# A change to a kernel

A Trainium2 kernel in raw Bass. Each change is traced through the code before it is run; then its result is given, and at the end why.

## The inputs

From the reference program:

~~~python
D_MODEL = 2048
BATCH = 1
SEQ = 512
DEPTH = 1
DEC_BATCH = 8
DEC_SEQ = 1
PAST_LEN = 1024
PAGE_SIZE = 128
MIX_WIDTH = D_MODEL
C_CONV = MIX_WIDTH // 2
N_HEADS = 8
HEAD_DIM = (MIX_WIDTH - C_CONV) // N_HEADS
ATTN_W = N_HEADS * HEAD_DIM
CONV_W = 31
N_IDX_HEADS = 16
D_IDX = 64
TOPK_MAX = 256
D_FF = 4 * D_MODEL
ROPE_THETA = 10000.0
EPS = 1e-6
Q_BLOCK = 128
IN_SPLITS = (C_CONV, 2 * C_CONV, 2 * C_CONV + ATTN_W, 2 * C_CONV + 2 * ATTN_W,
             2 * C_CONV + 3 * ATTN_W, 2 * C_CONV + 3 * ATTN_W + N_IDX_HEADS * D_IDX,
             2 * C_CONV + 3 * ATTN_W + N_IDX_HEADS * D_IDX + D_IDX)
D_IN = 2 * C_CONV + 3 * ATTN_W + N_IDX_HEADS * D_IDX + D_IDX + N_IDX_HEADS
kernel_name = 'hymba_conformer_dsa_step'
F32 = jnp.float32
_drawn_inputs = setup_inputs
def setup_inputs(seed: int = 0) -> dict:
    key = jax.random.key(seed)
    ks = iter(jax.random.split(key, 32))
    def nrm(shape, scale):
        return jax.random.normal(next(ks), shape, F32) * scale
    n_pages = PAST_LEN // PAGE_SIZE
    n_used = DEC_BATCH * n_pages
    n_pool = n_used + n_used // 4
    x_prompt = nrm((BATCH, SEQ, D_MODEL), 1.0)
    x_sample = nrm((DEC_BATCH, DEC_SEQ, D_MODEL), 1.0)
    cache_k = nrm((DEPTH, n_pool, PAGE_SIZE, N_HEADS, HEAD_DIM), 1.0)
    cache_v = nrm((DEPTH, n_pool, PAGE_SIZE, N_HEADS, HEAD_DIM), 1.0)
    cache_kidx = nrm((DEPTH, n_pool, PAGE_SIZE, D_IDX), 1.0)
    state_conv = nrm((DEPTH, DEC_BATCH, CONV_W - 1, C_CONV), 0.5)
    page_table = jax.random.permutation(next(ks), n_pool)[:n_used].reshape(DEC_BATCH, n_pages).astype(jnp.int32)
    c_prompt = nrm((BATCH, D_MODEL), 1.0)
    c_sample = nrm((DEC_BATCH, D_MODEL), 1.0)
    return {
        'x_prompt': x_prompt,
        'x_sample': x_sample,
        'cache_k': cache_k,
        'cache_v': cache_v,
        'cache_kidx': cache_kidx,
        'state_conv': state_conv,
        'page_table': page_table,
        'c_prompt': c_prompt,
        'c_sample': c_sample,
        'norm1_g': 1.0 + nrm((DEPTH, D_MODEL), 0.02),
        'w_ada': nrm((DEPTH, D_MODEL, 6 * D_MODEL), D_MODEL ** -0.5),
        'b_ada': nrm((DEPTH, 6 * D_MODEL), 0.02),
        'w_in': nrm((DEPTH, D_MODEL, D_IN), D_MODEL ** -0.5),
        'conv_w': nrm((DEPTH, CONV_W, C_CONV), CONV_W ** -0.5),
        'conv_b': nrm((DEPTH, C_CONV), 0.02),
        'conv_ln_g': 1.0 + nrm((DEPTH, C_CONV), 0.02),
        'conv_ln_b': nrm((DEPTH, C_CONV), 0.02),
        'w_out': nrm((DEPTH, MIX_WIDTH, D_MODEL), MIX_WIDTH ** -0.5),
        'norm2_g': 1.0 + nrm((DEPTH, D_MODEL), 0.02),
        'w_ff1': nrm((DEPTH, D_MODEL, D_FF), D_MODEL ** -0.5),
        'w_ff2': nrm((DEPTH, D_FF, D_MODEL), D_FF ** -0.5),
        'final_g': 1.0 + nrm((D_MODEL,), 0.02),
    }
def setup_inputs(seed=0):
    import zlib
    import numpy as np
    out = dict(_drawn_inputs(seed))
    spreads = {}
    factors = {'norm1_g': 2.83,
     'conv_b': 5.823,
     'conv_ln_g': 22.468,
     'conv_ln_b': 57.193,
     'norm2_g': 9.889,
     'final_g': 21.907}
    for name, (base, spread) in spreads.items():
        noise = np.random.default_rng([zlib.crc32(name.encode()), seed]).standard_normal(out[name].shape)
        drawn = base * np.exp(spread * noise) if base else spread * noise
        out[name] = __import__('jax').numpy.asarray(drawn.astype(out[name].dtype))
    for name, factor in factors.items():
        out[name] = (out[name] * factor).astype(out[name].dtype)
    return out
~~~

## The kernel

This version passes the check below. Parts that the changes do not touch are left out, as marked.

~~~python
import concourse.bass as bass
from concourse import mybir
F32 = mybir.dt.float32
F32R = mybir.dt.float32r
U32 = mybir.dt.uint32
I32 = mybir.dt.int32
ACT = mybir.ActivationFunctionType
ALU = mybir.AluOpType
AX = mybir.AxisListType.X
ds = bass.ds
P = 128
D = 2048
KT = D // P
NP = 512
NS = 8
N = NP + NS
# ... lines 17 to 22 left out
DI = 64
W = 31
PAST = 1024
PAGE = 128
PAGES = PAST // PAGE
# ... lines 28 to 43 left out
T_QI, T_MISC, T_Q, T_K, T_V, T_CONV, T_OUT, T_FF = 0, 8, 9, 17, 25, 33, 49, 65
# ... lines 45 to 49 left out
MISC_SKIP = P - DI - HI
ADA_FIRST = 14
ADA_OUT = KT // 2
ADA_GAP = 24 - ADA_FIRST - ADA_OUT
def build(nc, a, o):
    def at(name, shape, dt, offset):
        return nc.alloc_sbuf_tensor_at(name, shape, dt, offset=offset)
# ... lines 57 to 61 left out
    def region(start):
        here = [start]
        def put(name, shape, dt=F32):
            t = at(name, shape, dt, here[0])
            here[0] += size(shape)
            assert here[0] <= 229344, (name, here[0])
            return t
        put.here = here
        return put
    keep = region((nc.sbuf_base + 31) // 32 * 32)
    act_at = keep.here[0]
# ... lines 73 to 75 left out
    w_at = keep.here[0]
# ... lines 77 to 86 left out
    X = keep.here[0]
# ... lines 88 to 90 left out
    ada_lo = r0("ada_lo", [P, 2, 4 * 512], F32R)
    vrow = r0("vrow", [P, P])
    brow = r0("brow", [P, P])
    assert r0.here[0] <= act_at + 2 * 33280
    xtok = at("xtok", [P, 2, D], F32, X)
    s0 = region(X + 2 * 16640)
    xrow = s0("xrow", [NS, D])
# ... lines 98 to 104 stand in the diff
    xT = sx("xT", [P, KT, N])
    stat = region(sx.here[0])
    rstd = stat("rstd", [P, N])
    sq = stat("sq", [P, 2, N])
    cwrow = at("cwrow", [W, C], F32, stat.here[0])
    t1 = stat("t1", [P, 2, N])
    hs = stat("hs", [P, KT, NS])
    arow = stat("arow", [18, 512])
    csil = at("csil", [9, D], F32, XT)
    m0 = region(X)
    q = m0("q", [P, H, N])
    k = m0("k", [P, H, N])
    conv = m0("conv", [P, CT, N])
    qi = at("qi", [P, HI // 2, N], F32, X + 2 * 16640)
    sc = m0("sc", [P, 1280])
# ... lines 120 to 125 left out
    sm = at("sm", [H, TOPS + 1], F32, m0.here[0])
    sidx = m0("sidx", [NS, TOPS + 8])
    pq = m0("pq", [P, HI, NS])
    e0 = region(m0.here[0])
    iu = at("iu", [NS, 2, TOPS], U32, e0.here[0])
# ... lines 131 to 135 left out
    kvst = at("kvst", [P, 2, QT * P], F32, X + 2 * 16640)
    kvsts = at("kvsts", [NS, 2, P], F32, X + 2 * 16640 + 4096)
    kio = at("kio", [P, QT * DI + DI], F32, X)
    fi = at("fi", [NS, 4, TOPS], F32, e0.here[0])
# ... lines 140 to 142 left out
    qis = e0("qis", [DI, HI, NS])
# ... lines 144 to 147 left out
    ptab = e0("ptab", [NS, PAGES], I32)
    ptf = e0("ptf", [NS, PAGES])
# ... lines 150 to 152 left out
    l0 = region(m0.here[0])
# ... lines 154 to 163 left out
    ust = at("ust", [P, NS, W], F32, l0.here[0])
# ... lines 165 to 176 left out
    adl = at("adl", [P, 2, 4 * 512], F32, X + 16640)
    adl_hi = at("adl_hi", [P, 2, 4 * 512], F32R, X)
    adl_lo = at("adl_lo", [P, 2, 4 * 512], F32R, X + 2 * 16640)
    b_hi = at("b_hi", [P, FB, N], F32R, X)
    b_lo = at("b_lo", [P, FB, N], F32R, X + 16640)
# ... lines 182 to 186 left out
    ps = nc.alloc_psum_tensor("ps", [P, 8, 512], F32)
    xspill = nc.dram_tensor("xspill", [P, KT * N], F32).ap()
    def sem(name):
        return nc.alloc_semaphore(name)
    raw_landed = [sem(f"raw_landed{i}") for i in range(RAW)]
    ada_landed = [sem(f"ada_landed{i}") for i in range(4)]
    adl_landed = [sem("adl_landed0"), sem("adl_landed1")]
    hi_done, lo_done, split_used = sem("hi_done"), sem("lo_done"), sem("split_used")
    acc_done = sem("acc_done")
    free_dve, free_act = sem("free_dve"), sem("free_act")
    c_in, vec_in, ident_in, const_in, pt_in, xs_in = (
        sem("c_in"), sem("vec_in"), sem("ident_in"), sem("const_in"), sem("pt_in"), sem("xs_in"))
    x_in = [sem("x_in0"), sem("x_in1")]
    ones_set, silu_sig, silu_done = sem("ones_set"), sem("silu_sig"), sem("silu_done")
    c_tr, c_ready, vec_tr, vec_ready = sem("c_tr"), sem("c_ready"), sem("vec_tr"), sem("vec_ready")
    x_tr, x_copied_dve, x_copied_act = sem("x_tr"), sem("x_copied_dve"), sem("x_copied_act")
    ada_hi_done, ada_lo_done, ada_used, ada_row, ada_tr, mod_done = (
        sem("ada_hi_done"), sem("ada_lo_done"), sem("ada_used"), sem("ada_row"), sem("ada_tr"), sem("mod_done"))
    sq_done, sq_summed, var_mm, var_done, std_done, rstd_done = (
        sem("sq_done"), sem("sq_summed"), sem("var_mm"), sem("var_done"), sem("std_done"), sem("rstd_done"))
    t1_done, nhi_done, nlo_done, gain_done = sem("t1_done"), sem("nhi_done"), sem("nlo_done"), sem("gain_done")
    hs_done, hs_hi, spilled, reloaded = sem("hs_done"), sem("hs_hi"), sem("spilled"), sem("reloaded")
    swapped, ki_dup, wi_ready = sem("swapped"), sem("ki_dup"), sem("wi_ready")
    mt_tr, mt_dve, mt_act, kidx_stored = sem("mt_tr"), sem("mt_dve"), sem("mt_act"), sem("kidx_stored")
    isc_done, isc_relu, isc_added = sem("isc_done"), sem("isc_relu"), sem("isc_added")
    qis_set, pq_done, nw_mm, nw_done, kraw_in = (
        sem("qis_set"), sem("pq_done"), sem("nw_mm"), sem("nw_done"), sem("kraw_in"))
    kid_tr, kis_act, kis_dve, qisb_set, sdots, srelu, ssum, sadd = (
        sem("kid_tr"), sem("kis_act"), sem("kis_dve"), sem("qisb_set"), sem("sdots"), sem("srelu"), sem("ssum"), sem("sadd"))
    k_copied, kv_tr, kv_staged = sem("k_copied"), sem("kv_tr"), sem("kv_staged")
    kv_stored = [sem("kv_stored0"), sem("kv_stored1")]
    idx_ready, idx_tr, rows_ready, snew_ready = sem("idx_ready"), sem("idx_tr"), sem("rows_ready"), sem("snew_ready")
    qh_set, s_mm, p_max, p_exp, p_inv, p_ready, p_tr, pT_ready, pv_mm, pv_out = (
        sem("qh_set"), sem("s_mm"), sem("p_max"), sem("p_exp"), sem("p_inv"), sem("p_ready"), sem("p_tr"),
        sem("pT_ready"), sem("pv_mm"), sem("pv_out"))
    vh_in, st_in, kg_in, vg_in, ridx_set = sem("vh_in"), sem("st_in"), sem("kg_in"), sem("vg_in"), sem("ridx_set")
    qsb_set, qb_mm, km_done, sT_tr, s_max, s_exp, s_ready, sp_tr, pTs_ready, pvs_mm, pvs_out = (
        sem("qsb_set"), sem("qb_mm"), sem("km_done"), sem("sT_tr"), sem("s_max"), sem("s_exp"), sem("s_ready"),
        sem("sp_tr"), sem("pTs_ready"), sem("pvs_mm"), sem("pvs_out"))
    u_ready, u_staged, us_stated, u_stored, state_out = (
        sem("u_ready"), sem("u_staged"), sem("us_stated"), sem("u_stored"), sem("state_out"))
    u_zero, conv_done = sem("u_zero"), sem("conv_done")
    mu_mm, csub, cnorm, csig_done, mix_done, mhi, mlo = (
        sem("mu_mm"), sem("csub"), sem("cnorm"), sem("csig_done"), sem("mix_done"), sem("mhi"), sem("mlo"))
    qlo = sem("qlo")
    x_updated, hb_done, bhi, blo = sem("x_updated"), sem("hb_done"), sem("bhi"), sem("blo")
    g_in, f_tr, f_sum, f_var, f_std, f_y = (
        sem("g_in"), sem("f_tr"), sem("f_sum"), sem("f_var"), sem("f_std"), sem("f_y"))
    y_stored = [sem("y_stored0"), sem("y_stored1")]
    def loop(eng, n, body, first=1, last=0):
        for i in range(min(first, n)):
            body(i)
        if n - first - last == 1:
# ... lines 240 to 245 left out
    def pick(t, i):
        return t[:, ds(i, 1), :].rearrange("p a n -> p (a n)")
    def pick2(t, i):
        return t[:, ds(i, 1), :].rearrange("p a (h n) -> p (a h) n", h=2)
# ... lines 250 to 258 left out
    kidx_pages = a["cache_kidx"].rearrange("l n s d -> (l n) s d")
# ... lines 260 to 266 left out
    with nc.Block() as block:
        @block.sync
        def _(sp):
# ... lines 270 to 278 left out
            sp.dma_start(prow[:], a["page_table"].rearrange("(a b) p -> a (b p)", a=1)).then_inc(pt_in, 16)
# ... lines 280 to 286 left out
            def load_ada(c):
                for g in range(4):
                    if not isinstance(c, int):
                        sp.wait_ge(ada_lo_done, 4 * (c - 1) + g + 1)
                    sp.dma_start(ada[:, g, :].rearrange("p (k n) -> p k n", k=4), w_ada[:, g, :, ds(c * 512, 512)]
                                 ).then_inc(ada_landed[g], 16)
            loop(sp, ADA_FIRST, load_ada)
            def load(G, src, waits=(0, 1, 2, 3)):
                for uu in range(4):
                    if (not isinstance(G, int) or G >= 1) and waits[uu] is not None:
                        sp.wait_ge(lo_done, 4 * (G - 1) + waits[uu] + 1)
                    sp.dma_start(raw[:, uu, :].rearrange("p (k m) -> p k m", k=KU), src(uu)).then_inc(raw_landed[uu], 16)
            def in_tile(T, col):
                load(T, lambda uu: w_in[:, uu, :, ds(col, P)])
            def ada_pair(c, e, n):
                for g in range(2):
                    if isinstance(n, int) and n == 0:
                        pass
                    elif isinstance(n, int) and n > 2 * ADA_OUT:
                        sp.wait_ge(ada_used, 4 * ADA_FIRST + 2 * (n - 1) + g + 1)
                    else:
                        sp.wait_ge(ada_lo_done, 4 * ADA_FIRST + 2 * (n - 1) + g + 1)
                    sp.dma_start(adl[:, g, :].rearrange("p (k n) -> p k n", k=4), w_ada[:, 2 * e + g, :, ds(c * 512, 512)]
# ... lines 310 to 326 left out
            def conv_loop(j):
# ... lines 328 to 338 left out
                sp.dma_start(st[:], state[:, :, ds(j * P, P)]).then_inc(st_in, 16)
                if not isinstance(j, int) or j > 0:
                    sp.wait_ge(pv_mm, j)
                sp.dma_start(vh[:], kv_out[1][:, :, ds(j, 1), :].rearrange("p t a d -> p t (a d)")).then_inc(vh_in, 16)
# ... lines 343 to 352 left out
            sp.dma_start(xT[:].rearrange("p f n -> p (f n)"), xspill).then_inc(reloaded, 16)
            sp.wait_ge(s_mm, H)
            ada_pair(ADA_FIRST, 0, 0)
            def out_tiles(i):
                for e in range(2):
                    load(T_OUT + 2 + 2 * i + e, lambda uu: w_out[:, (uu + 2) % 4, :, ds((2 + 2 * i + e) * P, P)],
                         waits=(0, 2, None, 3))
                    ada_pair(ADA_FIRST + i + e, 1 - e, 2 * i + e + 1)
            loop(sp, KT // 2 - 1, out_tiles)
            def up_tile(b, i):
                load(T_FF + b * 16 + i, lambda uu: w_ff1[:, uu, :, ds((b * FB + i) * P, P)])
            def block_tiles(b, i0):
                with sp.Fori(i0, FB) as i:
                    up_tile(b, i)
                with sp.Fori(0, KT // 2) as i:
                    load(T_FF + b * 16 + 8 + i,
                         lambda uu: w_ff2[:, ds(b, 1), uu % 2, :, ds((2 * i + uu // 2) * P, P)].rearrange("p a k n -> p (a k) n"))
            up_tile(0, 0)
            ada_pair(ADA_FIRST + ADA_OUT - 1, 1, 2 * ADA_OUT - 1)
            up_tile(0, 1)
            for n in range(2 * ADA_GAP):
                ada_pair(ADA_FIRST + ADA_OUT + n // 2, n % 2, 2 * ADA_OUT + n)
# ... lines 375 to 380 left out
        def _(pool):
# ... lines 382 to 388 left out
                split_lo(G, gp)
                split_lo(G + 1, 1 - gp)
            nc.gpsimd.memset(ones[:], 1.0).then_inc(ones_set, 1)
            pool.wait_ge(pt_in, 16)
            with pool.Fori(0, NS // 2) as m:
                for e in range(2):
# ... lines 395 to 402 stand in the diff
                pool.wait_ge(rows_ready, 1)
                if not isinstance(j, int) or j > 0:
                    pool.wait_ge(km_done, j)
                    pool.wait_ge(vg_in, 32 * j)
                nc.gpsimd.tensor_copy(ridx[:], rows[:, :, ds(j, 1)].rearrange("p t a -> p (t a)")).then_inc(ridx_set, 1)
                pool.drain()
# ... lines 409 to 424 left out
            for h in range(H):
                pool.wait_ge(mhi, h + 1)
                nc.gpsimd.tensor_tensor(a_lo[:, CT + h, :], q[:, h, :], a_hi[:, CT + h, :].bitcast(F32), ALU.subtract
                                        ).then_inc(qlo, 1)
            pool.wait_ge(rstd_done, 2)
# ... lines 430 to 433 left out
        def _(act):
            def copy(out, in_):
                return nc.scalar.activation(out, in_, ACT.Copy)
            def split_hi(G, gp, which=range(4)):
                for uu in which:
                    act.wait_ge(raw_landed[uu], 16 * (G + 1))
                    if not isinstance(G, int) or G >= 2:
                        act.wait_ge(split_used, 4 * G + uu - 7)
                    copy(w_hi[:, 4 * gp + uu, :, :].rearrange("p k m -> p (k m)"), raw[:, uu, :]).then_inc(hi_done, 1)
            act.wait_ge(c_in, 32)
            nc.scalar.activation(csil[:], crow[:], ACT.Sigmoid).then_inc(silu_sig, 1)
            for n in range(1, 4 * QT, 2):
                act.wait_ge(x_tr, n + 1)
# ... lines 447 to 458 stand in the diff
            def hs_split(n):
                act.wait_ge(hs_done, n)
                copy(a_hi[:, :, NP:N], hs[:]).then_inc(hs_hi, 1)
            def norm_hi(n, shift):
                for f in range(KT):
                    act.wait_ge(t1_done, KT * n + f + 1)
                    nc.scalar.activation(a_hi[:, f, 0:NP], t1[:, f % 2, 0:NP], ACT.Identity,
# ... lines 466 to 471 stand in the diff
                    copy(ada_hi[:, g % 2, :], ada[:, g, :]).then_inc(ada_hi_done, 1)
            def ada_rows(c, bank):
                act.wait_ge(ada_used, 4 * (c + 1))
                if not isinstance(c, int) or c > 0:
                    act.wait_ge(ada_tr, c)
                copy(arow[:], ps[0:18, bank, :]).then_inc(ada_row, 1)
            def ada_chunks(i):
                for e in range(2):
                    c = 2 * i + e
# ... lines 481 to 500 stand in the diff
            def swap(T, tp, step):
                act.wait_ge(split_used, 4 * (T + 1))
                if not isinstance(T, int) or T >= 2:
                    act.wait_ge(free_dve, T - 1)
                for p0 in range(0, P, 2 * step):
                    copy(two(sw[p0:p0 + step, tp, :]), pair(tp)[p0 + step:p0 + 2 * step])
                    last = copy(two(sw[p0 + step:p0 + 2 * step, tp, :]), pair(tp)[p0:p0 + step])
                last.then_inc(swapped, 1)
            def qi_body(i):
                for e in range(2):
# ... lines 511 to 514 left out
                    split_hi(2 * i + e + 2, e)
# ... lines 516 to 518 left out
            copy(two(wiT[:]), pair(T_MISC)[DI:DI + HI]).then_inc(wi_ready, 1)
            copy(two(sw[0:32, 0, :]), pair(T_MISC)[32:64])
            copy(two(sw[32:64, 0, :]), pair(T_MISC)[0:32]).then_inc(swapped, 1)
            split_hi(T_MISC + 2, 0)
            act.wait_ge(free_dve, T_MISC + 1)
            copy(kiT[DI:P, :], kiT[0:DI, :]).then_inc(ki_dup, 1)
            copy(qis[:].rearrange("p (m e) b -> p m e b", e=2)[:, :, 0, :], qi[0:DI, :, NP:N])
            copy(qis[:].rearrange("p (m e) b -> p m e b", e=2)[:, :, 1, :], qi[DI:P, :, NP:N]).then_inc(qis_set, 1)
            act.wait_ge(mt_tr, 1)
            copy(kio[:, 0:QT * DI], ps[:, 6, 0:QT * DI])
            copy(kio[0:NS, QT * DI:], ps[0:NS, 7, 0:DI]).then_inc(mt_act, 1)
            act.wait_ge(mt_act, 1)
            act.dma_start(o["kidx_prompt"].rearrange("l b (t p) d -> p (l b t) d", p=P),
                          kio[:, 0:QT * DI].rearrange("p (t d) -> p t d", d=DI)).then_inc(kidx_stored, 16)
            act.dma_start(o["kidx_sample"].rearrange("l b s d -> (l b s) d"), kio[0:NS, QT * DI:]).then_inc(kidx_stored, 16)
            for n in range(3 * HI):
# ... lines 535 to 538 left out
                nc.scalar.activation(rs[:, n % 2, 0:w], ps[:, 4 + n % 4, 0:w], ACT.Relu, scale=DI ** -0.5).then_inc(isc_relu, 1)
            def q_body(i):
                for e in range(2):
# ... lines 542 to 549 left out
                    copy(qisb[e * DI:(e + 1) * DI, e, :], qis[:, :, ds(b, 1)].rearrange("p h a -> p (h a)"))
                    copy(wib[:], wisel[:, ds(b, 1), :].rearrange("p a n -> p (a n)")).then_inc(qisb_set, 1)
                    act.wait_ge(sdots, b + 1)
                    for c in range(2):
                        last = nc.scalar.activation(rs[0:HI, c, :], ps[0:HI, 6 + c, :], ACT.Relu, scale=DI ** -0.5)
                    last.then_inc(srelu, 1)
                    swap(T, tp, 64)
                    split_hi(T + 2, tp)
            loop(act, 4, q_body)
            def kv_flush(n, slot, out, out_s, h):
# ... lines 560 to 562 left out
                copy(kvst[:, slot, :], ps[:, 4, :])
                copy(kvsts[:, slot, :], ps[0:NS, 5, 0:P]).then_inc(kv_staged, 1)
                act.wait_ge(kv_staged, n + 1)
                act.dma_start(out[:, :, ds(h, 1), :].rearrange("p t a d -> p t (a d)"),
                              kvst[:, slot, :].rearrange("p (t d) -> p t d", d=P)).then_inc(kv_stored[slot], 16)
                act.dma_start(out_s[:, ds(h, 1), :].rearrange("p a d -> p (a d)"), kvsts[:, slot, :]).then_inc(kv_stored[slot], 16)
            def k_body(i):
                for e in range(2):
# ... lines 571 to 575 left out
                    split_hi(T + 2, tp)
                    act.wait_ge(free_dve, T + 1)
                    copy(pick(k, n), kv[:, tp, :]).then_inc(k_copied, 1)
            loop(act, 4, k_body)
            def v_body(i):
                for e in range(2):
# ... lines 582 to 589 left out
                    copy(two(kv[:, tp, :]), pair(tp))
                    copy(vs[:, ds(n, 1), :].rearrange("p a n -> p (a n)"),
                         pair(tp)[:, 1, NH - NS:NH]).then_inc(free_act, 1)
                    split_hi(T + 2, tp)
            loop(act, 4, v_body)
            def head_out(jj):
                act.wait_ge(pv_mm, jj + 1)
                copy(q[:, ds(jj, 1), 0:NP].rearrange("p a n -> p (a n)"), ps[:, 7, :]).then_inc(pv_out, 1)
# ... lines 598 to 600 left out
            def row_p(jj):
                act.wait_ge(sp_tr, jj + 1)
                copy(pTs[:], ps[:, 6, 256:272].rearrange("p (t h) -> p t h", t=2)).then_inc(pTs_ready, 1)
            def store_u(jj):
                copy(ost[0:W - 1, :], ps[0:W - 1, 7, 384:512])
                copy(ost[32:32 + NS, :], ps[0:NS, 5, 384:512]).then_inc(u_staged, 1)
                act.wait_ge(u_staged, jj + 1)
                act.dma_start(o["conv_prompt"].rearrange("l b w c -> (l b w) c")[:, ds(jj * P, P)], ost[0:W - 1, :]
                              ).then_inc(u_stored, 16)
                act.dma_start(o["conv_sample"].rearrange("l b w c -> b (l w) c")[:, W - 2, ds(jj * P, P)], ost[32:32 + NS, :]
                              ).then_inc(u_stored, 16)
            def conv_body(j):
# ... lines 613 to 621 left out
                copy(qh[:], pick(q, j)).then_inc(qh_set, 1)
                if not first:
                    act.wait_ge(qb_mm, j)
                copy(qsb[:], q[:, :, ds(NP + j, 1)].rearrange("p h a -> p (h a)")).then_inc(qsb_set, 1)
                split_hi(Ta + 2, pa, range(2))
                if not first:
                    head_out(j - 1)
                split_hi(Ta + 2, pa, range(2, 4))
# ... lines 630 to 634 left out
                copy(two(ua[:]), pair(pa)).then_inc(free_act, 1)
                split_hi(Ta + 3, 1 - pa, range(1))
# ... lines 637 to 644 left out
                split_hi(Ta + 3, 1 - pa, range(1, 2))
# ... lines 646 to 650 left out
                split_hi(Ta + 3, 1 - pa, range(2, 4))
# ... lines 652 to 654 left out
                copy(pr[:, 0:512], ps[:, 4, :])
                copy(pr[:, 512:896], ps[:, 5, 0:384])
                copy(pr[:, 896:1280], ps[:, 7, 0:384]).then_inc(pT_ready, 1)
# ... lines 658 to 669 left out
            for h in range(H):
                copy(a_hi[:, CT + h, :], q[:, h, :]).then_inc(mhi, 1)
            for c in range(CT):
                act.wait_ge(csub, c + 1)
                act.wait_ge(sq_summed, KT + c - 1)
                nc.scalar.activation(sq[:, c % 2, :], conv[:, c, :], ACT.Square).then_inc(sq_done, 1)
            std(2)
            for c in range(CT):
# ... lines 678 to 680 left out
                nc.scalar.activation(sq[:, c % 2, :], conv[:, c, :], ACT.Identity, scale=vec[:, 40 + c:41 + c],
# ... lines 682 to 684 left out
                if c >= 1:
                    act.wait_ge(mix_done, c)
                    copy(a_hi[:, c - 1, :], conv[:, c - 1, :]).then_inc(mhi, 1)
            act.wait_ge(mix_done, CT)
            copy(a_hi[:, CT - 1, :], conv[:, CT - 1, :]).then_inc(mhi, 1)
            def ada_beside(i, e):
                for g in range(2):
                    act.wait_ge(adl_landed[g], 16 * (2 * i + e + 1))
                    act.wait_ge(ada_used, 4 * (ADA_FIRST + i) + 2 * e + g - 1)
                    copy(adl_hi[:, g, :], adl[:, g, :]).then_inc(ada_hi_done, 1)
            def out_body(i):
                for e in range(2):
                    T, tp = T_OUT + 2 * i + e, (T_OUT + e) % 2
                    if e == 0 and not (isinstance(i, int) and i == 0):
                        ada_rows(ADA_FIRST + i - 1, 4)
                    if isinstance(i, int) and i == 0:
                        if e == 0:
                            act.wait_ge(qlo, H)
# ... lines 703 to 706 left out
                    split_hi(T + 2, tp)
                    act.wait_ge(x_updated, 2 * i + e + 1)
                    act.wait_ge(sq_summed, KT + CT + 2 * i + e - 1)
                    nc.scalar.activation(sq[:, e, :], pick(xT, 2 * i + e), ACT.Square).then_inc(sq_done, 1)
            loop(act, KT // 2, out_body)
            ada_rows(ADA_FIRST + ADA_OUT - 1, 4)
# ... lines 713 to 717 left out
            def block_body(b, last=False):
                def up(i):
                    for e in range(2):
                        n = 2 * i + e
                        split_hi(T_FF + b * 16 + n + 2, (T_FF + e) % 2)
                        act.wait_ge(hb_done, b * FB + n + 1)
                        copy(pick(b_hi, n), t1[:, e, :]).then_inc(bhi, 1)
                loop(act, FB // 2, up, first=0)
                def down(i):
                    for e in range(2):
                        split_hi(T_FF + b * 16 + 8 + 2 * i + e + 2, (T_FF + e) % 2)
# ... lines 729 to 733 left out
            for t in range(QT + 1):
# ... lines 735 to 738 left out
                nc.scalar.activation(fsq[0:n, :], ps[0:n, 4 * (t % 2):4 * (t % 2) + 4, :].rearrange("p a n -> p (a n)"), ACT.Square,
# ... lines 740 to 749 left out
        def _(dve):
# ... lines 751 to 765 left out
            for n in range(0, 4 * QT, 2):
                dve.wait_ge(x_tr, n + 1)
                t, g = n // 4, n % 4
                V.tensor_copy(xT[:, 4 * g:4 * g + 4, t * P:(t + 1) * P], ps[:, 4 + n % 4, :].rearrange("p (f n) -> p f n", f=4)
                              ).then_inc(x_copied_dve, 1)
            dve.wait_ge(x_tr, 4 * QT + 1)
            V.tensor_copy(xT[:, :, NP:N], ps[:, 4, 0:KT * NS].rearrange("p (f n) -> p f n", f=KT)).then_inc(x_copied_dve, 1)
            def inv_std(n, width):
                dve.wait_ge(sq_summed, (KT, KT + CT, 2 * KT + CT)[n - 1])
# ... lines 775 to 778 left out
                V.scalar_tensor_tensor(sq[:, 0, :], rstd[:], -0.5, rstd[:], ALU.mult, ALU.mult)
                dve.drain()
                V.tensor_tensor(sq[:, 0, :], sq[:, 0, :], t1[:, 1, :], ALU.mult)
                dve.drain()
                V.scalar_tensor_tensor(rstd[:], sq[:, 0, :], 1.5, rstd[:], ALU.add, ALU.mult).then_inc(rstd_done, 1)
# ... lines 784 to 789 left out
            def mods(c, bank):
                dve.wait_ge(ada_tr, c + 1)
                parts = ps[:, bank, 0:72].rearrange("p (f n) -> p f n", f=4)
                V.tensor_copy(mod[:, ds(4 * c, 4), :], parts[:, :, 0:9])
                dve.drain()
                V.tensor_tensor(mod[:, ds(4 * c, 4), :], mod[:, ds(4 * c, 4), :], parts[:, :, 9:18], ALU.add).then_inc(mod_done, 1)
            def ada_chunks(i):
                for e in range(2):
                    ada_low(2 * i + e)
                    if not isinstance(i, int) or i > 0:
                        mods(2 * i + e - 2, 2 + e)
            def add_bias(f0, f1):
                V.tensor_tensor(mod[:, f0:f1, :], mod[:, f0:f1, :], bada[:, f0:f1].unsqueeze(2).broadcast_to([P, f1 - f0, 9]), ALU.add)
                dve.drain()
            def gains(n):
                V.scalar_tensor_tensor(gain[:, n, :, :], mod[:, 16 + 48 * n:32 + 48 * n, :], 1.0,
# ... lines 806 to 823 stand in the diff
                dve.drain()
                V.tensor_tensor(hs[:], hs[:], mod[:, shift:shift + KT, 1:9], ALU.add).then_inc(hs_done, 1)
                dve.drain()
                def scaled(f):
                    if f >= 2:
                        dve.wait_ge(nlo_done, (KT + 1) * n + f)
                    if n or f >= 2:
                        dve.wait_ge(nhi_done, KT * n + max(f - 1, 0))
                    V.scalar_tensor_tensor(t1[:, f % 2, 0:NP], xT[:, f, 0:NP], gain[:, n, f, 0:1], rstd[:, 0:NP],
                                           ALU.mult, ALU.mult).then_inc(t1_done, 1)
                def low(f):
                    dve.wait_ge(nhi_done, KT * n + f + 1)
# ... lines 836 to 841 stand in the diff
                    if f + 1 < KT:
# ... lines 843 to 849 stand in the diff
                V.tensor_tensor(sw[:, tp, :], sw[:, tp, :], rope[:, cos + 1, :], ALU.mult)
                dve.drain()
                V.tensor_tensor(out, kv[:, tp, :], sw[:, tp, :], ALU.add).then_inc(free_dve, 1)
            dve.wait_ge(const_in, 112)
            loop(dve, 4, lambda i: [rotate(2 * i + e, e, 2, pick(qi, 2 * i + e)) for e in range(2)])
            dve.wait_ge(swapped, T_MISC + 1)
            V.tensor_tensor(two(kv[0:DI, 0, :]), pair(T_MISC)[0:DI], two(rope[0:DI, 2, :]), ALU.mult)
            V.tensor_tensor(sw[0:DI, 0, :], sw[0:DI, 0, :], rope[0:DI, 3, :], ALU.mult)
            dve.drain()
            V.tensor_tensor(kiT[0:DI, :], kv[0:DI, 0, :], sw[0:DI, 0, :], ALU.add).then_inc(free_dve, 1)
            dve.wait_ge(qis_set, 1)
            V.tensor_tensor(pq[0:DI, :, :], qis[:], kiT[0:DI, NP:N].unsqueeze(1).broadcast_to([DI, HI, NS]), ALU.mult
                            ).then_inc(pq_done, 1)
            V.memset(qisb[DI:P, 0, :], 0.0)
            V.memset(qisb[0:DI, 1, :], 0.0)
# ... lines 865 to 872 left out
            V.tensor_scalar(nw[:], ps[0:NS, 5, 0:HI * NS], DI ** -0.5, 0.0, ALU.mult, ALU.max).then_inc(nw_done, 1)
# ... lines 874 to 923 left out
            def top_rows(r):
# ... lines 925 to 929 left out
                V.tensor_copy(sidx[:, ds(r * 8, 8)], i8[:, 0, :])
# ... lines 931 to 952 left out
            for page in range(PAGES):
                V.tensor_scalar(fi[:, 3, :], fi[:, 0, :], float(page), ptf[:, page:page + 1], ALU.is_equal, ALU.mult)
# ... lines 955 to 979 left out
            def lag_scores(jj):
# ... lines 981 to 988 left out
                for t in range(2):
                    last = V.tensor_scalar(sT[:, t, :], sT[:, t, :], SCALE, smask[:, t, ds(jj, 1)], ALU.mult, ALU.add)
                last.then_inc(km_done, 1)
                taps(0, 10)
            def lag_softmax(jj):
                dve.wait_ge(sT_tr, jj + 1)
                V.tensor_copy(sm[:, 0:TOPS], ps[0:H, 6, 0:TOPS])
                V.tensor_copy(sm[:, TOPS:TOPS + 1], snew[:, ds(jj, 1)])
# ... lines 997 to 1007 left out
            def lag_rest(jj):
                taps(12, 24)
                dve.wait_ge(pvs_mm, jj + 1)
                V.tensor_tensor(yb2[:], vs[:, :, ds(jj, 1)].rearrange("p h a -> p (h a)"), ps[:, 6, 304:312], ALU.mult)
                dve.drain()
                V.tensor_tensor(q[:, :, ds(NP + jj, 1)].rearrange("p h a -> p (h a)"), yb2[:], ps[:, 6, 288:296], ALU.add
# ... lines 1014 to 1016 left out
                V.scalar_tensor_tensor(conv[:, ds(jj, 1), 0:NP].rearrange("p a n -> p (a n)"), acc[:, 0, :], cwb[:, W:W + 1],
# ... lines 1018 to 1023 left out
                V.tensor_scalar(conv[:, ds(jj, 1), NP:N].rearrange("p a n -> p (a n)"), yb[:], cwb[:, W:W + 1], None, ALU.add
# ... lines 1025 to 1072 left out
            for c in range(CT):
                dve.wait_ge(csig_done, c + 1)
                V.tensor_tensor(conv[:, c, :], sq[:, c % 2, :], t1[:, c % 2, :], ALU.mult).then_inc(mix_done, 1)
# ... lines 1076 to 1078 left out
            def residual(units, m, gate, tp):
                dve.wait_ge(split_used, units)
                acc_p = pair(tp)
                xm = pick(xT, m)
                g0 = mod[:, ds(gate + m, 1), 0:1].rearrange("p a n -> p (a n)")
                gs = mod[:, ds(gate + m, 1), 1:9].rearrange("p a n -> p (a n)")
# ... lines 1085 to 1091 left out
            def ada_beside(i, e):
                for g in range(2):
                    n = 4 * (ADA_FIRST + i) + 2 * e + g
# ... lines 1095 to 1098 left out
            def out_body(i):
                for e in range(2):
# ... lines 1101 to 1107 left out
                    if e == 1 and not (isinstance(i, int) and i == 0):
                        mods(ADA_FIRST + i - 1, 5)
            loop(dve, KT // 2, out_body)
            dve.drain()
            mods(ADA_FIRST + ADA_OUT - 1, 5)
            dve.drain()
            add_bias(4 * ADA_FIRST, 4 * (ADA_FIRST + ADA_OUT))
            gains(1)
            inv_std(3, D)
            normed(1, 48)
            for c in range(24 - ADA_GAP, 24):
                mods(c, 5)
            dve.drain()
            add_bias(96 - 4 * ADA_GAP, 96)
            def up(b, i):
                for e in range(2):
# ... lines 1124 to 1126 left out
                    V.tensor_scalar(two(sq[:, e, :]), pair(tp), 0.0, None, ALU.max)
                    dve.drain()
                    V.tensor_tensor(two(t1[:, e, :]), two(sq[:, e, :]), pair(tp), ALU.mult).then_inc(hb_done, 1)
# ... lines 1130 to 1158 left out
        def _(pe):
            mm, tr = nc.tensor.matmul, nc.tensor.transpose
            def transpose(out, in_):
                n = in_.shape[0]
                return tr(out, in_, ident[0:n, 0:n])
# ... lines 1164 to 1177 left out
            for n in range(4 * QT):
# ... lines 1179 to 1181 left out
                if n >= 4:
                    if n % 2:
                        pe.wait_ge(x_copied_act, (n - 4) // 2 + 1)
                    else:
                        pe.wait_ge(x_copied_dve, (n - 4) // 2 + 1)
# ... lines 1187 to 1190 left out
            pe.wait_ge(x_copied_dve, 7)
# ... lines 1192 to 1195 left out
            def sum_squares(f, count, slot, n):
                pe.wait_ge(sq_done, n + 1)
                for h in range(2):
                    last = mm(ps[:, 6 + h, 0:NH], ones[:], sq[:, slot, h * NH:(h + 1) * NH], start=(f == 0), stop=(f == count - 1))
                last.then_inc(sq_summed, 1)
                return last
            def ada_group(bank, g, kt0, hi_, lo_):
                for kk in range(4):
                    for w in (hi_, lo_):
                        last = mm(ps[0:18, bank, :], cT[:, kt0 + kk, :], w[:, g, kk * 512:(kk + 1) * 512],
                                  start=(kt0 + kk == 0 and w is hi_), stop=(kt0 + kk == KT - 1 and w is lo_))
# ... lines 1207 to 1212 left out
            def ada_chunks(i):
                for e in range(2):
                    c = 2 * i + e
                    if not isinstance(i, int) or i > 0:
                        pe.wait_ge(ada_row, c - 1)
# ... lines 1218 to 1223 stand in the diff
                        mod_tr(c - 1, 3 - e)
            def ada_beside(i, e):
                if e == 0:
                    pe.wait_ge(ada_row, ADA_FIRST + i)
                for g in range(2):
                    pe.wait_ge(ada_lo_done, 4 * (ADA_FIRST + i) + 2 * e + g + 1)
                    ada_group(4, g, 8 * e + 4 * g, adl_hi, adl_lo)
            def late_tr(c):
                pe.wait_ge(mod_done, c)
# ... lines 1233 to 1251 stand in the diff
            mod_tr(ADA_FIRST - 1, 3)
            def halves(T, tp, gp, uu, kk, kt, x_hi, x_lo, start, stop, skip=0):
                whi, wlo = w_hi[:, 4 * gp + uu, kk, skip:P], w_lo[:, 4 * gp + uu, kk, skip:P]
                out = [ps[0:P - skip, 2 * tp + h, 0:NH] for h in range(2)]
                for w, x, first, end in ((whi, x_hi, start, False), (whi, x_lo, False, False), (wlo, x_hi, False, stop)):
                    for h in range(2):
                        last = mm(out[h], w, x[:, kt, h * NH:(h + 1) * NH], start=first, stop=end)
                return last
            def tile(T, tp, G, gp, free, mid=None, ada_part=None, skip=0, k0=0):
                if free is not None:
                    pe.wait_ge(*free)
                mids = mid if isinstance(mid, dict) else {2: mid}
                for uu in range(4):
                    if mids.get(uu) is not None:
                        mids[uu]()
                    if uu == 3 and ada_part is not None:
# ... lines 1268 to 1273 left out
            def two_tiles(T, frees, ready, ada_part=None, k0=0):
# ... lines 1275 to 1278 left out
                for n in range(KT - KU):
                    if n % 4 == 0:
                        pe.wait_ge(lo_done, 4 * (T + 1) + n // 4 + 1)
                    ready((n + k0) % KT)
                    for t in range(2):
                        product(t, n, n % 4)
                if ada_part is not None:
# ... lines 1286 to 1288 left out
                for t in range(2):
                    for n in range(KT - KU, KT):
                        if t == 0:
                            ready((n + k0) % KT)
                        last = product(t, n, n % 4)
                    last.then_inc(split_used, 4)
            def normed_ready(n):
                def ready(kt):
                    pe.wait_ge(nlo_done, (KT + 1) * n + kt + 2)
                return ready
# ... lines 1299 to 1302 left out
            two_tiles(T_QI, [(mod_done, ADA_FIRST)], normed_ready(0))
# ... lines 1304 to 1311 left out
            for t in range(QT):
                transpose(ps[:, 6, t * DI:(t + 1) * DI], kiT[0:DI, t * P:(t + 1) * P])
            transpose(ps[0:NS, 7, 0:DI], kiT[0:DI, NP:N]).then_inc(mt_tr, 1)
            pe.wait_ge(pq_done, 1)
            pe.wait_ge(mt_dve, 1)
            mm(ps[0:NS, 5, 0:HI * NS], ones[0:DI, 0:NS], pq[0:DI, :, :].rearrange("p h b -> p (h b)"), start=True, stop=True
# ... lines 1318 to 1321 left out
            for n in range(3 * HI):
# ... lines 1323 to 1325 left out
                rows_ = slice(h % 2 * DI, h % 2 * DI + DI)
                mm(ps[:, 4 + n % 4, 0:(t + 1) * P], qi[rows_, h // 2, t * P:(t + 1) * P], kiT[rows_, 0:(t + 1) * P],
                   start=True, stop=True).then_inc(isc_done, 1)
            def q_body(i):
                for e in range(2):
# ... lines 1331 to 1333 left out
                    def dots():
# ... lines 1335 to 1341 left out
                        for c in range(2):
                            last = mm(ps[0:HI, 6 + c, :], qisb[:, e, :],
                                      kisT[:, ds(i, 1), c * 512:(c + 1) * 512].rearrange("p a n -> p (a n)"), start=True, stop=True)
# ... lines 1345 to 1352 left out
            def kv_transposes(n, slot_tp, ready):
                pe.wait_ge(*ready)
# ... lines 1355 to 1367 left out
            def v_body(i):
                for e in range(2):
                    n = 2 * i + e
                    T, tp = T_V + n, (T_V + e) % 2
                    if isinstance(i, int):
                        free = (free_dve, T - 1)
                        ready = (free_dve, T_V) if n == 0 else (free_act, n)
                    else:
                        free, ready = (free_act, n - 1), (free_act, n)
                    tile(T, tp, T, tp, free, mid=lambda: kv_transposes(8 + n - 1, 1 - tp, ready))
# ... lines 1378 to 1427 left out
            def conv_body(j):
# ... lines 1429 to 1451 left out
                for t in range(QT):
                    last = mm(where[t], qh[:, t * P:(t + 1) * P], k[:, ds(j, 1), 0:(t + 1) * P].rearrange("p a n -> p (a n)"),
# ... lines 1454 to 1490 left out
            for c in range(CT):
                if c == 0:
                    pe.wait_ge(csub, 1)
                sum_squares(c, CT, c % 2, KT + c)
            def mixed(kt):
                pe.wait_ge(*((qlo, kt - CT + 1) if kt >= CT else (mlo, kt + 1)))
            two_tiles(T_OUT, [(free_act, T_OUT - T_V)], mixed, lambda T: ada_beside(0, T - T_OUT), k0=CT)
            def sum_squares_of(m, slot):
                pe.wait_ge(sq_done, KT + CT + m + 1)
                for h in range(2):
                    last = mm(ps[:, 6 + h, 0:NH], ones[:], sq[:, slot, h * NH:(h + 1) * NH],
                              start=isinstance(m, int) and m == 0, stop=isinstance(m, int) and m == KT - 1, skip_group_check=True)
                last.then_inc(sq_summed, 1)
            def out_body(i):
                for e in range(2):
                    m = 2 * i + e
                    T, tp = T_OUT + m, (T_OUT + e) % 2
                    def last_squares():
                        sum_squares_of(m - 2, e)
                        if e == 1:
                            late_tr(ADA_FIRST + i - 1)
# ... lines 1512 to 1610 left out
~~~

## The check

Each version is built for the chip and then run in the instruction-level simulator with its race detector on. The run must end, and the outputs must be finite and agree with the reference within bounds. A version can fail by a data race, a semaphore race, a deadlock, NaN or inf, wrong values, a read of memory that it has not written, or a refusal by the build. The simulator fills memory that was never written with NaN and refuses most reads of bytes that still belong to an earlier tile.

## Change 1, to the kernel above

~~~diff
--- before.py
+++ after.py
@@ -98,7 +98,7 @@
     crow = s0("crow", [9, D])
     assert s0.here[0] <= X + 3 * 16640, s0.here
     prow = at("prow", [1, NS * PAGES], I32, w_at)
-    kraw = at("kraw", [P, NS // 2, PAGES, 2, DI], F32, w_at + 16384)
+    kraw = at("kraw", [P, NS // 2, 2, 2, 4 * DI], F32, w_at + 16384)
     kisT = at("kisT", [P, NS // 2, PAST], F32, X + 16640)
     XT = X + 3 * 16640
     sx = region(XT)
@@ -395,8 +395,8 @@
                     for page in range(PAGES):
                         r = pool.value_load(prow[0:1, ds(m * (2 * PAGES) + e * PAGES + page, 1)], min_val=0,
                                             max_val=a["cache_kidx"].shape[1] - 1)
-                        pool.dma_start(kraw[:, ds(m, 1), page, e, :].rearrange("p a d -> p (a d)"),
-                                       kidx_pages[ds(r, 1)].rearrange("a s d -> s (a d)")).then_inc(kraw_in, 16)
+                        pool.dma_start(kraw[32 * (page % 4):32 * (page % 4 + 1), ds(m, 1), page // 4, e, :].rearrange("p a d -> p (a d)"),
+                                       kidx_pages[ds(r, 1)].rearrange("a (s k) d -> (a s) (k d)", k=4)).then_inc(kraw_in, 16)
             loop(pool, 17, lambda i: split_pair(2 * i, 0), first=0)
             split_lo(34, 0)
             def gathers(j):
@@ -447,12 +447,10 @@
                 t, g = n // 4, n % 4
                 copy(xT[:, 4 * g:4 * g + 4, t * P:(t + 1) * P], ps[:, 4 + n % 4, :].rearrange("p (f n) -> p f n", f=4)
                      ).then_inc(x_copied_act, 1)
-            def squares(x_of, n0, count, ready):
-                for f in range(count):
-                    ready(f)
-                    if n0 + f >= 2:
-                        act.wait_ge(sq_summed, n0 + f - 1)
-                    nc.scalar.activation(sq[:, f % 2, :], x_of(f), ACT.Square).then_inc(sq_done, 1)
+            def square(f):
+                if f >= 2:
+                    act.wait_ge(sq_summed, f - 1)
+                nc.scalar.activation(sq[:, f % 2, :], xT[:, f, :], ACT.Square).then_inc(sq_done, 1)
             def std(n):
                 act.wait_ge(var_done, n)
                 nc.scalar.activation(rstd[:], t1[:, 1, :], ACT.Sqrt).then_inc(std_done, 1)
@@ -466,6 +464,8 @@
                                          bias=mod[:, shift + f, 0:1]).then_inc(nhi_done, 1)
             def ada_high(c):
                 for g in range(4):
+                    if isinstance(c, int) and c < 4 and c + g > 0:
+                        square(4 * c + g - 1)
                     act.wait_ge(ada_landed[g], 16 * (c + 1))
                     if not isinstance(c, int) or 4 * c + g >= 2:
                         act.wait_ge(ada_used, 4 * c + g - 1)
@@ -481,20 +481,20 @@
                     ada_high(c)
                     if not isinstance(c, int) or c > 0:
                         ada_rows(c - 1, 1 - e)
+            act.wait_ge(x_copied_dve, 9)
             ada_chunks(0)
-            act.wait_ge(x_copied_dve, 9)
-            squares(lambda f: xT[:, f, :], 0, KT, lambda f: None)
+            ada_chunks(1)
+            square(KT - 1)
             std(1)
-            ada_chunks(1)
             for m in range(NS // 2):
                 act.wait_ge(kid_tr, 2 * m + 2)
-                copy(kisT[:, m, 512:1024], ps[:, 5, :]).then_inc(kis_act, 1)
+                copy(kisT[:, m, 512:1024].rearrange("p (s k) -> p s k", k=4),
+                     ps[:, 5, :].rearrange("p (k s) -> p s k", k=4)).then_inc(kis_act, 1)
             loop(act, ADA_FIRST // 2 - 2, lambda i: ada_chunks(2 + i), first=0)
+            split_hi(0, 0)
             ada_rows(ADA_FIRST - 1, 1)
-            act.wait_ge(rstd_done, 1)
+            split_hi(1, 1)
             act.dma_start(xspill, xT[:].rearrange("p f n -> p (f n)")).then_inc(spilled, 16)
-            split_hi(0, 0)
-            split_hi(1, 1)
             act.wait_ge(ada_used, 4 * ADA_FIRST)
             hs_split(1)
             norm_hi(0, 0)
@@ -806,18 +806,17 @@
                                        vec[:, 16 * n:16 * n + 16].unsqueeze(2).broadcast_to([P, KT, 9]), ALU.add, ALU.mult)
                 dve.drain()
             ada_chunks(0)
+            ada_chunks(1)
             inv_std(1, D)
-            ada_chunks(1)
             for m in range(NS // 2):
                 dve.wait_ge(kid_tr, 2 * m + 1)
-                V.tensor_copy(kisT[:, m, 0:512], ps[:, 4, :]).then_inc(kis_dve, 1)
+                V.tensor_copy(kisT[:, m, 0:512].rearrange("p (s k) -> p s k", k=4),
+                              ps[:, 4, :].rearrange("p (k s) -> p s k", k=4)).then_inc(kis_dve, 1)
             loop(dve, ADA_FIRST // 2 - 2, lambda i: ada_chunks(2 + i), first=0)
-            mods(ADA_FIRST - 2, 2)
-            mods(ADA_FIRST - 1, 3)
-            dve.drain()
-            add_bias(0, 4 * ADA_FIRST)
+            dve.drain()
+            add_bias(0, 32)
             gains(0)
-            def normed(n, shift):
+            def normed(n, shift, between=None):
                 V.tensor_tensor(hs[:], xT[:, :, NP:N], rstd[:, NP:N].unsqueeze(1).broadcast_to([P, KT, NS]), ALU.mult)
                 dve.drain()
                 V.tensor_tensor(hs[:], hs[:], gain[:, n, :, 1:9], ALU.mult)
@@ -836,6 +835,8 @@
                     V.scalar_tensor_tensor(a_lo[:, f, 0:NP], t1[:, f % 2, 0:NP], mod[:, shift + f, 0:1],
                                            a_hi[:, f, 0:NP].bitcast(F32), ALU.add, ALU.subtract).then_inc(nlo_done, 1)
                 scaled(0)
+                if between is not None:
+                    between()
                 dve.wait_ge(hs_hi, n + 1)
                 V.tensor_tensor(a_lo[:, :, NP:N], hs[:], a_hi[:, :, NP:N].bitcast(F32), ALU.subtract).then_inc(nlo_done, 1)
                 for f in range(KT):
@@ -843,7 +844,8 @@
                         scaled(f + 1)
                     low(f)
             dve.wait_ge(ada_used, 4 * ADA_FIRST)
-            normed(0, 0)
+            normed(0, 0, lambda: (mods(ADA_FIRST - 2, 2), mods(ADA_FIRST - 1, 3)))
+            add_bias(32, 4 * ADA_FIRST)
             def rotate(T, tp, cos, out):
                 dve.wait_ge(swapped, T + 1)
                 V.tensor_tensor(two(kv[:, tp, :]), pair(tp), two(rope[:, cos, :]), ALU.mult)
@@ -1218,6 +1220,8 @@
                     for g in range(4):
                         pe.wait_ge(ada_lo_done, 4 * c + g + 1)
                         ada_group(e, g % 2, 4 * g, ada_hi, ada_lo)
+                        if isinstance(c, int) and c < 4:
+                            sum_squares(4 * c + g, KT, g % 2, 4 * c + g)
                     if not isinstance(i, int) or c > 2:
                         pe.wait_ge(mod_done, c - 2)
                     if not isinstance(i, int) or c > 0:
@@ -1233,19 +1237,17 @@
                 mod_tr(c, 5)
             pe.wait_ge(c_ready, 1)
             pe.wait_ge(vec_ready, 1)
-            ada_chunks(0)
             pe.wait_ge(x_copied_act, 8)
             pe.wait_ge(x_copied_dve, 9)
-            for f in range(KT):
-                sum_squares(f, KT, f % 2, f)
+            ada_chunks(0)
             ada_chunks(1)
             pe.wait_ge(kraw_in, 16 * NS * PAGES)
             for n in range(NS):
                 if n >= 2:
                     pe.wait_ge((kis_dve, kis_act)[n % 2], n // 2)
-                for page in range(4):
-                    last = transpose(ps[:, 4 + n % 2, page * P:(page + 1) * P],
-                                     kraw[:, n // 2, 4 * (n % 2) + page, :, :].rearrange("p e d -> p (e d)"))
+                for key in range(4):
+                    last = transpose(ps[:, 4 + n % 2, key * P:(key + 1) * P],
+                                     kraw[:, n // 2, n % 2, :, key * DI:(key + 1) * DI])
                 last.then_inc(kid_tr, 1)
             loop(pe, ADA_FIRST // 2 - 2, lambda i: ada_chunks(2 + i), first=0)
             pe.wait_ge(mod_done, ADA_FIRST - 2)
~~~

### Trace

1. Hunks in order.
 - `kraw` becomes `[P, 4, 2, 2, 256]`.
 - Pool gathers write 32 partitions per page.
 - ACT `squares` becomes `square(f)`, called inside `ada_high` for int c < 4. The `x_copied_dve` wait moves up, and `ada_chunks(1)` precedes `std(1)`.
 - The `kisT` copies are permuted.
 - `split_hi(0, 0)` and `split_hi(1, 1)` move earlier, and the ACT wait on `rstd_done` goes.
 - DVE runs `inv_std` after `ada_chunks(1)`. The bias add is split in two, and `mods(12)`, `mods(13)` move into `normed` through `between`.
 - PE interleaves `sum_squares` (banks 6, 7) with `ada_group` (banks 0, 1), moves the x waits up, and transposes `kraw` by key.

2. Size of `kraw`: 4·2·2·256·4 = 16384 bytes, and the old shape gives 4·8·2·64·4 = 16384. No growth.

3. Gather. The destination slice `[32, 1, 256]` flattens to `[32, 256]`. The source `[1, 128, 64]` as `(a s) (k d)` with k=4 is `[32, 256]`, 1024 contiguous bytes per row. Partition 32·(page%4)+s holds keys 4s..4s+3. Page 0 uses partitions 0-31, block 0. Page 5 uses 32-63, block 1. Page 7 uses 96-127, block 1. All 64 destinations are disjoint and fill the tile. The partition step stays in dim 0, as the DMA rules of the Trainium skill require. The count is 64·16 = 1024, equal to `16 * NS * PAGES`.

4. Transposes. For n=0, key=0 the input is `kraw[:, 0, 0, :, 0:64]`, shape `[128, 2, 64]`, into 128 output columns. Row e·64+d, column key·128+p. Is a two-level free pattern legal? Its steps (256 and 1 elements) are plain element steps within one partition, which the operand encoding carries; only a shape check of the builder could object, and none is printed. The helper uses `in_.shape[0]` = 128 alone. This risk stays small but open.

5. Does the permutation restore the order? PSUM column k·128+p goes to `kisT` column 4p+k. With p = 32·pg+s that is 128·pg+4s+k, the key's position. Block 1 (n odd, bank 5) goes to 512:1024 on ACT; n=7 is m=3, e.g. page 7 (pg=3), s=31, k=3 lands at 511 of the half. The partition half e matches batch 2m+e as before. Values agree.

6. Can the interleaved squares deadlock? Let u=4c+g. ACT at u issues `square(u-1)`, then waits `ada_used >= u-1`. PE at u waits `ada_lo_done >= u+1`, runs the group, then waits `sq_done >= u+1`, that is `square(u)`, which ACT issues at u+1 before its own `ada_used >= u`, a group PE has already passed.
 - u=0: ACT has no square, copies `ada_hi`; DVE lowers; PE groups, waits `sq_done` 1; ACT at u=1 issues `square(0)`.
 - u=7: PE needs `square(7)`, issued at c=2, g=0. Before it ACT runs `ada_rows(0)`, needing `ada_used` 8-4=4: met.
 - u=11: `square(11)` follows `ada_rows(1)`, needing `ada_used` 8 and `ada_tr` 1. `mod_tr(0)` is at the end of PE c=1, after `sum_squares(7)`: met.
 - u=15: `square(15)` follows `ada_rows(2)`, needing `ada_used` 12 and `ada_tr` 2. `mod_tr(1)` ends PE c=2, after `sum_squares(11)`: met.
 `square(f)` also waits `sq_summed >= f-1`, sums 0..f-2, all behind PE. No cycle.

7. Slots: `square(f)` writes `f % 2`; the reader uses `g % 2`, equal to u%2. The start flag is at f=0, stop at 15. Banks 6 and 7 are shared with no ada group, so one group's first matmul clears no bits of another.

8. Do the squares read finished `xT`? DVE parts (f 0-3, 8-11, and the sample columns) are covered by `act.wait_ge(x_copied_dve, 9)`. ACT wrote f 4-7 and 12-15 itself; its last copies are n=13 and 15, which `x_copied_dve` does not prove complete. The first such read is `square(4)`, at u=5. At u=2 ACT already waited `ada_used >= 1`, and PE's first group now stands behind `pe.wait_ge(x_copied_act, 8)`. That orders it. The same two PE waits free banks 4-7 before `sum_squares(0)`.

9. Does `inv_std(1)` later hurt? It waits `sq_summed` 16, which PE reaches at the end of its c=3 group loop. ACT `std(1)` waits `var_done`, fed by DVE after `ada_chunks(1)`, whose mods(1) needs `ada_tr` 2, from step 6. Its scratch in `sq` follows all sixteen sums.

10. Early `split_hi(0, 0)` writes w_hi, near `prow` and `kraw`. ACT has waited `kid_tr` 8 for m=3, so every gather and transpose is over. Pool's low split follows ACT's increments (its body is not printed). `raw_landed` needs SP `load(0)`, with no wait, after chunk 13, whose waits are `ada_lo_done` up to 52. `split_hi(1, 1)` needs `lo_done`, from Pool, free after its gathers. Neither needs `ada_rows(13)`.

11. The removed `rstd_done` wait also ordered the spill after xT writes, but was not needed for that. ACT has that order through `kid_tr` 8, since PE passed `x_copied_act` 8 and `x_copied_dve` 9 first. The spill reads only `xT`.

12. Split bias. `gains(0)` reads `mod` 16:32 and the shift reads 0:16; chunks 0-7 hold these, and loop mods reach chunk 11, followed by a drain. `add_bias(0, 32)` drains too. `mods(12)` and `mods(13)` write columns 48:56, while ACT's bias reads 0:16: disjoint. `add_bias(32, 56)` adds the rest once.

13. Does `between` close a cycle? `mods(13)` waits `ada_tr` 14, from `mod_tr(13)`, after `ada_row` 14 and `mod_done` 12. `ada_row` 14 comes after `split_hi(0, 0)` only, and mods(11) in the DVE loop gives 12. ACT reaches `hs_split` independently and DVE issued `hs_done` earlier. PE's projection into banks 0-3 waits `(mod_done, ADA_FIRST)`, so DVE's reads of banks 2 and 3, and ACT's of bank 1, come first.

14. Is `mods(13)`'s last add finished before `add_bias(32, 56)`, with no drain just before it? The skill warns that DVE program order does not make read-after-write safe. But `scaled(f)` waits `nlo_done >= f` up to 15, increments from DVE instructions later than the mods on this FIFO engine, and `low(15)` stands behind `nhi_done` 16. The last-of-several increment covering earlier work is how `swapped` works on ACT. The read is ordered.

15. Weighing: no fault found. The riskiest new access is the DVE read-modify-write of `mod` columns 52:56, closed by `dve.wait_ge(nlo_done, (KT + 1) * n + f)`; beside it stands the three-dimensional transpose operand, a possible build refusal. The forecast is a pass.

Verdict before the run: it passes the check (chance of passing: 83 in 100).

### Result

The version was refused by the build.

~~~text
AssertionError: matmul: the stationary operand (lhsT) lowers to [[4096, 128], [256, 2], [1, 64]], which must be a [K, M] pattern with exactly one free dimension (got 3 dims including the partition dim); slice or rearrange lhsT so its free dims merge (the compiler back end: "RHS AP can only have one free dimension")
  line 1610, in kernel: build(nc, a, o)
  line 1160, in build: @block.tensor
  line 1249, in _: last = transpose(ps[:, 4 + n % 2, key * P:(key + 1) * P],
  line 1165, in transpose: return tr(out, in_, ident[0:n, 0:n])
~~~

## Trying a fix

Step 4 left this refusal open as a risk. The message's [[4096, 128], [256, 2], [1, 64]] is `kraw[:, n // 2, n % 2, :, key * DI:(key + 1) * DI]`: 4·2·2·256 = 4096 elements per partition, two batches 256 apart, 64 elements each. The new shape put four keys between the batches; in the old layout they lay 64 apart and merged into one run of 128. A repair must give each transpose one free dimension and keep batch e on rows 64e to 64e+63. A `kraw` with the batches adjacent per key would do, but it would cut the gather's 1024-byte rows into four 256-byte pieces. Two 64-column transposes per key keep the gather.

~~~diff
--- before.py
+++ after.py
@@ -1247,6 +1247,7 @@
                     pe.wait_ge((kis_dve, kis_act)[n % 2], n // 2)
                 for key in range(4):
-                    last = transpose(ps[:, 4 + n % 2, key * P:(key + 1) * P],
-                                     kraw[:, n // 2, n % 2, :, key * DI:(key + 1) * DI])
+                    for e in range(2):
+                        last = transpose(ps[e * DI:(e + 1) * DI, 4 + n % 2, key * P:(key + 1) * P],
+                                         kraw[:, n // 2, n % 2, e, key * DI:(key + 1) * DI])
                 last.then_inc(kid_tr, 1)
             loop(pe, ADA_FIRST // 2 - 2, lambda i: ada_chunks(2 + i), first=0)
~~~

Each stationary operand becomes [128, 64] with unit step, and its output fills 64 PSUM partitions by 128 columns, so both halves rebuild the rows that `kisT` expects. `kid_tr` still rises once per n, on the last transpose. No space is added. The new risk is an output that starts at partition 64, a legal column tile but used by no printed matmul; the reordered bias adds and early splits have also never run. A pass is likelier. Chance of passing: 76 in 100.

The patched version was refused by the build.

~~~text
DOES NOT COMPILE: (Matmult: I-5460)Source Kernel "kernel:"File "kernel.py",line 1165 [INTERNAL_ERROR] [NCC_IBIR151] PSUM partition on transpose matrix multiplication outputs must be 0, got partition 64 instead!
[cut]
~~~

### A second try, on top of the first

The run shows that the first cause was right and its patch fell short. The stationary operand is accepted, but NCC_IBIR151 demands PSUM partition 0 of every transpose output, and `ps[e * DI:(e + 1) * DI, ...]` starts at 64 for e=1. The message is cut after its first sentence. So each transpose must read one run and fill partitions from 0. In the gathered rows 128 adjacent elements are two keys of one batch, keys 2j and 2j+1. Transposed, key 2j+i fills rows 64i to 64i+63 at column 256e+128j+s. The copies into `kisT` must then move batch e to rows 64e and key 4s+2j+i to its column: four copies per half. This keeps the gather's 1024-byte rows.

~~~diff
--- before.py
+++ after.py
@@ -489,6 +489,9 @@
             for m in range(NS // 2):
                 act.wait_ge(kid_tr, 2 * m + 2)
-                copy(kisT[:, m, 512:1024].rearrange("p (s k) -> p s k", k=4),
-                     ps[:, 5, :].rearrange("p (k s) -> p s k", k=4)).then_inc(kis_act, 1)
+                for e in range(2):
+                    for i in range(2):
+                        last = copy(kisT[e * DI:(e + 1) * DI, m, 512:1024].rearrange("p (s j i) -> p i j s", j=2, i=2)[:, i, :, :],
+                                    ps[i * DI:(i + 1) * DI, 5, e * 256:(e + 1) * 256].rearrange("p (j s) -> p j s", j=2))
+                last.then_inc(kis_act, 1)
             loop(act, ADA_FIRST // 2 - 2, lambda i: ada_chunks(2 + i), first=0)
             split_hi(0, 0)
@@ -811,6 +814,9 @@
             for m in range(NS // 2):
                 dve.wait_ge(kid_tr, 2 * m + 1)
-                V.tensor_copy(kisT[:, m, 0:512].rearrange("p (s k) -> p s k", k=4),
-                              ps[:, 4, :].rearrange("p (k s) -> p s k", k=4)).then_inc(kis_dve, 1)
+                for e in range(2):
+                    for i in range(2):
+                        last = V.tensor_copy(kisT[e * DI:(e + 1) * DI, m, 0:512].rearrange("p (s j i) -> p i j s", j=2, i=2)[:, i, :, :],
+                                             ps[i * DI:(i + 1) * DI, 4, e * 256:(e + 1) * 256].rearrange("p (j s) -> p j s", j=2))
+                last.then_inc(kis_dve, 1)
             loop(dve, ADA_FIRST // 2 - 2, lambda i: ada_chunks(2 + i), first=0)
             dve.drain()
@@ -1247,7 +1253,6 @@
                     pe.wait_ge((kis_dve, kis_act)[n % 2], n // 2)
                 for key in range(4):
-                    for e in range(2):
-                        last = transpose(ps[e * DI:(e + 1) * DI, 4 + n % 2, key * P:(key + 1) * P],
-                                         kraw[:, n // 2, n % 2, e, key * DI:(key + 1) * DI])
+                    last = transpose(ps[:, 4 + n % 2, key * P:(key + 1) * P],
+                                     kraw[:, n // 2, n % 2, key // 2, key % 2 * P:(key % 2 + 1) * P])
                 last.then_inc(kid_tr, 1)
             loop(pe, ADA_FIRST // 2 - 2, lambda i: ada_chunks(2 + i), first=0)
~~~

Every transpose is now [128, 128] with unit step and output from partition 0, which meets both messages. The four copies cover all 64·256 pieces of a half once. Counts stay: one increment per half, on the last copy, as `swapped` does. New risks are DVE copies that move 64 partitions, which ACT's `swap` does but no printed DVE line, and the change's other reorderings, still unrun. A pass remains likelier. Chance of passing: 80 in 100.

The patched version passed the check.

The run confirms that every transpose of the patched version meets both build rules and that the four copies restore the order; it was not run on a chip. The patch cures the fault and keeps the gather, giving up one copy per half for four. "A legal column tile" is false of a transpose output, as the first run showed. "Must read one run" is too strong: one free dimension suffices. No other printed place needs mending.

## Why change 1 failed

The deciding rule is the first message's: a stationary operand has exactly one free dimension. The Trainium skill (TensorE page) gives `out = in.T @ identity` and `lhsT.T @ rhs`, which makes the data the stationary operand. Before the change, `"p e d -> p (e d)"` merged the two batches. The second rule, from the compiler back end, is that a transpose writes PSUM from partition 0; the old `ps[:, 4 + n % 2, ...]` met it.

On a chip. The build refuses this version, so no program exists and nothing reaches a chip.

The trace in hindsight. Step 4 went wrong. It found the right operand and wrote its free steps as "256 and 1 elements", then called them "plain element steps within one partition, which the operand encoding carries". That took the general operand form as enough for a stationary operand, and left the question "small but open" where it should have been settled. Step 15 repeated it as "a possible build refusal" and still forecast a pass.

The printed code pointed at the answer. The removed lines flatten the same input with `.rearrange("p e d -> p (e d)")`; the new call has no rearrange, and none could merge a 256 step with a count of 64. The stationary operand `cT[:, kt0 + kk, :]` of `ada_group` likewise has one free dimension.

The other numbers recount correctly: 16384 bytes for `kraw`, 1024 for `kraw_in`, and column 511 in step 5. The patched version keeps the gather, and its four copies per half put each key in the column that step 5 gives it.

To carry over. When a change of layout alters what a TensorE transpose or weight operand slices, write out the steps and counts of that operand and check that its free dimensions merge into one. Here the outer step had to equal the inner count of 64 and was 256. If the repair splits the transpose, check too that each output starts at PSUM partition 0.
